# A change to a kernel

A Trainium2 kernel in Tile. Each change is traced through the code before it is run; then its result is given, and at the end why.

## The inputs

From the reference program:

~~~python
D_MODEL = 1024
BATCH = 1
SEQ = 256
DEPTH = 1
N_HEADS = 8
HEAD_DIM = 64
ATTN_WIDTH = N_HEADS * HEAD_DIM
MOBA_BLOCK = 256
MOBA_TOPK = 3
MOBA_Q_CHUNK = 64
POOL_WINDOWS = (2, 4, 8, 16)
POOL_GROUPS = len(POOL_WINDOWS)
POOL_WIDTH = D_MODEL // 2
POOL_GROUP_WIDTH = POOL_WIDTH // POOL_GROUPS
N_BRANCHES = 2
IN_WIDTH = 3 * ATTN_WIDTH + POOL_WIDTH + N_BRANCHES * D_MODEL
REL_BUCKETS = 32
REL_MAX_DIST = 128
N_EXPERT_GROUPS = 4
EXPERTS_PER_GROUP = 8
N_EXPERTS = N_EXPERT_GROUPS * EXPERTS_PER_GROUP
EXPERT_TOPK = 2
D_EXPERT = D_MODEL // 2
N_MOD = 6
EPS = 1e-6
NEG_INF = -1e30
V_DIM = 2 * HEAD_DIM
QK_WIDTH = N_HEADS * 2 * HEAD_DIM
ATTN_WIDTH_2 = N_HEADS * V_DIM
Q_BLOCK = 128
SUBLN_EPS = 1e-5
LRU_WIDTH = D_MODEL
LRU_BLOCKS = 16
LRU_BLOCK_W = LRU_WIDTH // LRU_BLOCKS
CONV_WIDTH = 4
LRU_C = 8.0
N_GROUPS = 4
N_EXPERTS_2 = N_GROUPS * EXPERTS_PER_GROUP
TOP_K_INNER = 2
EXPERT_FF = 512
ROUTER_BIAS_SCALE = 0.01
PLE_DIM = 256
NORM_EPS = 1e-6
def setup_inputs(seed=0):
    out = dict(first_inputs(seed))
    for name, value in second_inputs(seed + 1).items():
        if name != "x":
            out[name + "_2"] = value
    return out
def setup_inputs(seed=0):
    import zlib
    import numpy as np
    out = dict(_drawn_inputs(seed))
    spreads = {}
    factors = {'norm1_g': 3.501,
     'b_gate': 8.0,
     'b_router_group': 64.0,
     'b_router_expert': 11.591,
     'lam_q1_2': 14.945,
     'b_rg_2': 29.054,
     'b_ig_2': 8.0,
     'b_rt_group_2': 20.513,
     'b_rt_expert_2': 4.297,
     'g_ple_2': 6.898}
    for name, (base, spread) in spreads.items():
        noise = np.random.default_rng([zlib.crc32(name.encode()), seed]).standard_normal(out[name].shape)
        drawn = base * np.exp(spread * noise) if base else spread * noise
        out[name] = jnp.asarray(drawn.astype(out[name].dtype))
    for name, factor in factors.items():
        out[name] = (out[name] * factor).astype(out[name].dtype)
    return out
~~~

## The kernel

This version passes the check below. Parts that the changes do not touch are left out, as marked.

~~~python
import math
from contextlib import ExitStack
from itertools import islice
import numpy as np
import concourse.bass as bass
import concourse.tile as tile
from concourse import mybir
from concourse._compat import with_exitstack
F32 = mybir.dt.float32
F32R = mybir.dt.float32r
BF16 = mybir.dt.bfloat16
I32 = mybir.dt.int32
U32 = mybir.dt.uint32
AF = mybir.ActivationFunctionType
OP = mybir.AluOpType
X = mybir.AxisListType.X
PSUM = bass.MemoryType.PSUM
DRAM = bass.MemoryType.DRAM
P = 128
D = 1024
KC = D // P
T = 256
PIECE = 1024
PPC = 2
HALF = PIECE // 2
AHEAD = 4
CH = PIECE * PPC
NB8 = 20
NS = 3
NR = 36
E = 32
CAP = 64
XB = 4
NEG = -1e30
EPS = 1e-6
VEC = {}
def _vec_layout():
    o = 0
    for name, n in (("c", 8), ("b_ada", 48), ("norm1_g", 8), ("b_gate", 16), ("pool_scale", 4),
                    ("norm2_g", 8), ("norm_f_g", 8), ("g_mix", 8), ("b_conv", 8), ("w_conv", 32),
                    ("b_rg", 8), ("b_ig", 8), ("lru_lambda", 8), ("g_moe", 8), ("g_ple", 8),
                    ("g_final", 8), ("g_subln", 1), ("lam", 4)):
        VEC[name] = (o, n)
        o += n
    return o
NVEC = _vec_layout()
class Stream:
    def __init__(self, nc, pool, src, depth):
        self.nc, self.pool, self.src, self.depth = nc, pool, src, depth
        self.n = src.shape[0]
        self.tiles = {}
        self.next = 0
        self.pos = 0
    def floor(self, piece):
        c = piece // PPC
        while self.next < min(self.n, c + self.depth):
            t = self.pool.tile([P, CH], F32, tag="s8", name=f"ring{self.next}")
            self.nc.sync.dma_start(t, self.src[self.next])
            self.tiles[self.next] = t
            self.next += 1
    def at(self, piece, n=1):
        c, o = divmod(piece, PPC)
        assert o + n <= PPC
        return self.tiles[c][:, o * PIECE:(o + n) * PIECE]
    def take(self, n=1):
        i = self.pos
        self.pos += n
        return i
@with_exitstack
def two_blocks(ctx: ExitStack, tc: tile.TileContext, a, dbg=None):
    nc = tc.nc
    dbg = dbg or {}
    stop = dbg.get("stop")
    const = ctx.enter_context(tc.tile_pool(name="const", bufs=1))
    s8 = ctx.enter_context(tc.tile_pool(name="s8", bufs=NB8))
    q4 = ctx.enter_context(tc.tile_pool(name="q4", bufs=2))
    t2 = ctx.enter_context(tc.tile_pool(name="t2", bufs=7))
    t1 = ctx.enter_context(tc.tile_pool(name="t1", bufs=8))
    tiny = ctx.enter_context(tc.tile_pool(name="tiny", bufs=2))
    psy = ctx.enter_context(tc.tile_pool(name="psy", bufs=4, space=PSUM))
    pss = ctx.enter_context(tc.tile_pool(name="pss", bufs=4, space=PSUM))
    dram = ctx.enter_context(tc.tile_pool(name="dram", bufs=1, space=DRAM))
    ctx.enter_context(tc.manual_schedule())
    count = [0]
    def new(pool, shape, tag, dt=F32):
        count[0] += 1
        return pool.tile(shape, dt, tag=tag, name=f"{tag}_{count[0]}")
    def big(dt=F32):
        return new(s8, [P, KC, T], "s8", dt)
    def ybank():
        return new(psy, [P, 2, T], "y")
    def sbank(shape=(P, 512)):
        return new(pss, list(shape), "s")
# ... lines 94 to 97 left out
    def dump(name, src):
        if name in dbg:
            nc.gpsimd.dma_start(dbg[name], src)
    st = Stream(nc, s8, a["w_all"], NB8 - 8 - NS)
    vec = const.tile([P, NVEC], F32, name="vec")
    nc.sync.dma_start(vec, a["vec"])
    xT = big()
    nc.scalar.dma_start(xT, a["xT"])
    relb = const.tile([E, 8], F32, name="relb")
# ... lines 107 to 111 left out
    rbias = const.tile([P, 2, 36], F32, name="rbias")
    for i, n in enumerate(("rb1", "rb2")):
        src = a[n]
        nc.scalar.dma_start(rbias[:, i], bass.AP(tensor=src.tensor, offset=src.offset, ap=[[0, P], [1, 36]]))
    st.floor(0)
    def v(name, i=0, n=1):
        o = VEC[name][0]
        return vec[:, o + i:o + i + n]
    ident = const.tile([P, P], F32, name="ident")
    pool.memset(ident, 0.0)
    pool.affine_select(ident, ident, pattern=[[1, P]], compare_op=OP.not_equal, fill=1.0, base=0,
                       channel_multiplier=-1)
    flip = new(t1, [P, P], "t1")
    pool.memset(flip, 0.0)
    pool.affine_select(flip, flip, pattern=[[1, P]], compare_op=OP.not_equal, fill=1.0, base=1 - P,
                       channel_multiplier=1)
    mean = const.tile([P, KC, 2], F32, name="mean")
# ... lines 129 to 131 left out
    ones = const.tile([P, P], F32, name="ones")
    dve.memset(ones, 1.0)
    eps = const.tile([P, 2], F32, name="eps")
    dve.memset(eps[:, 0:1], EPS)
    dve.memset(eps[:, 1:2], 1e-5)
    before = const.tile([P, P], BF16, name="before")
    ones_b = const.tile([P, P], BF16, name="ones_b")
    dve.memset(ones_b, 1.0)
    pool.memset(before, 1.0)
    pool.affine_select(before, before, pattern=[[1, P]], compare_op=OP.is_gt, fill=0.0, base=0,
                       channel_multiplier=-1)
    causal = const.tile([P, T], F32, name="causal")
# ... lines 144 to 146 left out
    early = const.tile([P, 16], F32, name="early")
    pool.iota(early, pattern=[[1, 16]], base=1, channel_multiplier=0, allow_small_or_imprecise_dtypes=True)
    dve.reciprocal(early, early)
    islot = const.tile([P, XB, CAP], F32, name="islot")
    pool.iota(islot, pattern=[[T, XB], [1, CAP]], base=0, channel_multiplier=0,
              allow_small_or_imprecise_dtypes=True)
    slot = const.tile([P, T // CAP, E], F32, name="slot")
    for hh in range(2):
        pool.iota(slot[hh * CAP:(hh + 1) * CAP], pattern=[[CAP, T // CAP], [T, E]], base=0,
                  channel_multiplier=1, allow_small_or_imprecise_dtypes=True)
    erow = const.tile([P, E], F32, name="erow")
    pool.iota(erow, pattern=[[1, E]], base=0, channel_multiplier=0, allow_small_or_imprecise_dtypes=True)
    trow = const.tile([1, 2, E], BF16, name="trow")
    for i in range(2):
        dve.tensor_scalar(trow[:, i], erow[0:1], float(T), None, op0=OP.mult)
    down = const.tile([P, 4], F32, name="down")
    pool.iota(down, pattern=[[-1, 4]], base=4, channel_multiplier=0, allow_small_or_imprecise_dtypes=True)
    pow2 = const.tile([1, E], F32, name="pow2")
# ... lines 165 to 167 left out
    mod = const.tile([P, 48], F32, name="mod")
    warm = const.tile([P, 1], F32, name="warm")
    def table(func):
        act(warm, eps[:, 0:1], func)
    class Mean:
        def __init__(self, n=1):
            self.n = n
            self.ps = sbank([n, T])
        def add(self, sq, k):
            mm(self.ps, mean[:, k, 0:self.n], sq, start=(k == 0), stop=(k == KC - 1))
        def by_token(self):
            row = new(t1, [self.n, T], "t1")
            dve.tensor_copy(row, self.ps)
            tp = sbank([P, 2, self.n])
            for t in range(2):
                nc.tensor.transpose(tp[:, t], row[:, t * P:(t + 1) * P], ident[0:self.n, 0:self.n])
            return tp
    def square(src):
        sq = new(t1, [P, T], "t1")
        act(sq, src, AF.Square)
        return sq
    def rsqrt(src, e=0):
        r = new(tiny, [P, 2, 1], "rs")
        act(r, src, AF.Sqrt, bias=eps[:, e:e + 1])
        dve.reciprocal(r, r)
        return r
    def row_of(col):
        ps = sbank([P, T])
        for t in range(2):
            nc.tensor.transpose(ps[:, t * P:(t + 1) * P], col[:, t].to_broadcast([P, P]), ident)
        return ps
    def normed(h, cols, row, shift=None):
        ts = []
        def scaled(k):
            t = new(t1, [P, T], "t1")
            dve.scalar_tensor_tensor(t, xT[:, k], cols[:, k:k + 1], row, op0=OP.mult, op1=OP.mult)
            ts.append(t)
        scaled(0)
        for k in range(KC):
# ... lines 207 to 212 left out
            else:
                nc.scalar.copy(h[0][:, k], ts[k])
                (pool if k % 2 else dve).tensor_tensor(h[1][:, k], ts[k], h[0][:, k].bitcast(F32),
                                                       op=OP.subtract)
    def halves(h, l, src, scale=None):
        if scale is None:
            nc.scalar.copy(h, src)
            dve.tensor_tensor(l, src, h.bitcast(F32), op=OP.subtract)
        else:
            act(h, src, AF.Copy, scale=scale)
            dve.scalar_tensor_tensor(l, src, scale, h.bitcast(F32), op0=OP.mult, op1=OP.subtract)
    cut = {}
    def split(i, half):
        src = st.at(i)[:, half * HALF:(half + 1) * HALF]
        if half == 0:
            cut[i] = new(s8, [P, 2, 2, HALF], "s8", F32R)
        wh, wl = cut[i][:, half, 0], cut[i][:, half, 1]
        nc.scalar.copy(wh, src)
        dve.tensor_tensor(wl, src, wh.bitcast(F32), op=OP.subtract)
        return wh, wl
    def three(out, w, x, first, last):
        (wh, wl), (xh, xl) = w, x
        mm(out, wh, xh, start=first, stop=False, skip_group_check=True)
        mm(out, wh, xl, start=False, stop=False, skip_group_check=True)
        mm(out, wl, xh, start=False, stop=last, skip_group_check=True)
    back = []
    def tick():
        for g in list(back):
            if next(g, back) is back:
                back.remove(g)
    def drain():
        while back:
            tick()
    class Job:
        def __init__(self, n, prod, post=None, halved=True):
            self.i = st.take(n)
            self.n, self.prod, self.post, self.halved = n, prod, post, halved
    class Halves:
        def __init__(self, job, ready, ahead):
            self.job, self.ready, self.ahead = job, ready, ahead
        def __call__(self, half):
            self.ahead(self.job, half)
            return self.ready.pop((self.job, half))
    def run(jobs):
# ... lines 257 to 260 left out
        def ahead(job, half):
            n = where[job, half] + AHEAD if job else AHEAD
            while made[0] < min(n, len(units)):
                u = units[made[0]]
                ready[u] = split(u[0].i, u[1])
                made[0] += 1
        st.floor(jobs[0].i)
        ahead(None, 0)
        for n, j in enumerate(jobs):
            st.floor(j.i)
            j.prod(Halves(j, ready, ahead) if j.halved else st.at(j.i, j.n))
            if j.post:
                j.post()
            tick()
    def features(w, x, nk=KC, out=None, m=0):
        out = ybank()[:, 0] if out is None else out
        per = HALF // P
        for k in range(nk):
            half, o = divmod(m * nk + k, per)
            if o == 0 or k == 0 and m == 0:
                w.now = w(half)
            wh, wl = (t[:, o * P:(o + 1) * P] for t in w.now)
            three(out, (wh, wl), (x[0][:, k], x[1][:, k]), k == 0, k == nk - 1)
        return out
    def tokens(w, x, out, k0, width, first):
        per = HALF // width
        for half in range(2):
            wh, wl = w(half)
            for i in range(per):
                k = k0 + half * per + i
                c = slice(i * width, (i + 1) * width)
                for t in range(2):
                    s = slice(t * P, (t + 1) * P)
                    mm(out[t], x[0][:, k, s], wh[:, c], start=first(k, t), stop=False, skip_group_check=True)
                    mm(out[t], x[0][:, k, s], wl[:, c], start=False, stop=False, skip_group_check=True)
                    mm(out[t], x[1][:, k, s], wh[:, c], start=False, stop=(k == KC - 1), skip_group_check=True)
    def stats_later(m_acc, sq, k):
        def gen():
            yield
            m_acc.add(sq, k)
        back.append(gen())
    class Tokens:
        def __init__(self, wr):
            self.wr = wr
            self.tp = [[sbank() for q in range(2)] for t in range(2)]
            self.zq = new(psy, [P, 2, NR], "y")
            self.ss = new(tiny, [P, 2, 5], "ssq")
            self.rest = new(tiny, [P, 2], "rest")
        def chunk(self, k):
            q, i = divmod(k, 4)
            for t in range(2):
                nc.tensor.transpose(self.tp[t][q][:, i * P:(i + 1) * P], xT[:, k, t * P:(t + 1) * P], ident)
            for t in range(2):
                mm(self.zq[:, t], xT[:, k, t * P:(t + 1) * P], self.wr[:, k], start=(k == 0 and t == 0),
                   stop=(k == KC - 1), skip_group_check=True)
            if k % 2 or k == KC - 2:
                part = k // 2 if k < KC - 1 else 4
                c = slice((i - 1 if k % 2 and k < KC - 1 else i) * P, (i + 1) * P)
                for t in range(2):
                    junk = new(t1, [P, T], "t1")
                    act(junk[:, 0:c.stop - c.start], self.tp[t][q][:, c], AF.Square,
                        accum_out=self.ss[:, t, part:part + 1])
            if k == KC - 2:
                dve.tensor_reduce(self.rest, self.ss[:, :, 0:4], axis=X, op=OP.add)
                dve.tensor_scalar(self.rest, self.rest, 1.0 / D, EPS, op0=OP.mult, op1=OP.add)
        def later(self, k):
            def gen():
                yield
                self.chunk(k)
            back.append(gen())
        def root(self):
            r = new(tiny, [P, 2, 1], "rs")
            for t in range(2):
                act(r[:, t], self.ss[:, t, 4:5], AF.Sqrt, bias=self.rest[:, t:t + 1], scale=1.0 / D)
            dve.reciprocal(r, r)
            return r
    def moe(tok, gain, shift, rb, depth, late_jobs, hooks):
        def small(n, name):
            return new(tiny, [P, 2, n], name)
        def bc(x, n):
            return x.to_broadcast([P, 2, n])
        r = tok.root()
        cp = new(psy, [P, 3, E], "y")
        mm(cp[:, 0:2], ones_b[0:1, :], trow, start=True, stop=False, skip_group_check=True)
        z = new(t1, [P, 2, NR], "t1")
        for t in range(2):
            dve.scalar_tensor_tensor(z[:, t], tok.zq[:, t], r[:, t], rb, op0=OP.mult, op1=OP.add)
        h2h, h2l = (new(s8, [P, 2, D], "s8", F32R) for _ in range(2))
        turns = []
        for q in range(2):
            for t in range(2):
                s = slice(q * 512, (q + 1) * 512)
                act(h2h[:, t, s], tok.tp[t][q], AF.Copy, scale=r[:, t])
                turns.append((h2l[:, t, s], tok.tp[t][q], r[:, t], h2h[:, t, s].bitcast(F32)))
        table(AF.Exp)
        def low():
            out, tp, s, hi = turns.pop(0)
            dve.scalar_tensor_tensor(out, tp, s, hi, op0=OP.mult, op1=OP.subtract)
        zg = z[:, :, 0:4]
        gm = small(1, "gm")
        dve.tensor_reduce(gm, zg, axis=X, op=OP.max)
        go = small(4, "go")
        dve.tensor_tensor(go, zg, bc(gm, 4), op=OP.is_equal)
        dve.tensor_tensor(go, go, down[:, None, :].to_broadcast([P, 2, 4]), op=OP.mult)
        gf = small(1, "gf")
        dve.tensor_reduce(gf, go, axis=X, op=OP.max)
        dve.tensor_tensor(go, go, bc(gf, 4), op=OP.is_equal)
        dve.tensor_scalar(go, go, -NEG, NEG, op0=OP.mult, op1=OP.add)
        zm = new(t1, [P, 2, E], "t1")
        dve.tensor_tensor(zm.rearrange("p t (g e) -> p t g e", g=4),
                          z[:, :, 4:36].rearrange("p t (g e) -> p t g e", g=4),
                          go[:, :, :, None].to_broadcast([P, 2, 4, 8]), op=OP.add)
        m8 = small(8, "m8")
        i8 = new(tiny, [P, 2, 8], "i8", U32)
        for t in range(2):
            dve.max(m8[:, t], zm[:, t])
        for t in range(2):
            dve.max_index(i8[:, t], m8[:, t], zm[:, t])
        choice = new(tiny, [P, 2, 2, 1], "choice")
        dve.tensor_copy(choice.rearrange("p k t o -> p t (k o)"), i8[:, :, 0:2])
        oh = new(t1, [P, 2, 2, E], "t1")
        dve.tensor_tensor(oh, erow[:, None, None, :].to_broadcast([P, 2, 2, E]),
                          choice.to_broadcast([P, 2, 2, E]), op=OP.is_equal)
        both = new(t1, [P, 2, E], "t1", BF16)
        dve.tensor_tensor(both, oh[:, 0], oh[:, 1], op=OP.add)
        for i, w, t in ((0, before, 0), (1, before, 1), (1, ones_b, 0), (2, ones_b, 0), (2, ones_b, 1)):
            mm(cp[:, i], w, both[:, t], start=False, stop=True, skip_group_check=True)
        low()
        dve.tensor_tensor(oh, oh, cp[:, None, 0:2, :].to_broadcast([P, 2, 2, E]), op=OP.mult)
        keys = new(tiny, [P, 2, 2, 1], "keys")
        dve.tensor_reduce(keys, oh, axis=X, op=OP.add)
        def onehots(n, ncap, base, to=None):
            kb = keys
            if base:
                kb = to["kb"] if to else new(tiny, [P, 2, 2, 1], "kb")
                dve.tensor_scalar(kb, keys, float(-base), None, op0=OP.add)
            g = to["g"] if to else new(t2, [P, 2, n * ncap], "t2", F32R)
            for t in range(2):
                eq = to["eq"][:, :, 0:n * ncap] if to else new(t2, [P, 2, n * ncap], "t2")
                eq = eq.rearrange("p k (a b) -> p k a b", a=n)
                dve.tensor_tensor(eq, islot[:, None, :n, :ncap].to_broadcast([P, 2, n, ncap]),
                                  kb[:, :, t, :, None].to_broadcast([P, 2, n, ncap]), op=OP.is_equal)
                dve.tensor_tensor(g[:, t].rearrange("p (a b) -> p a b", a=n), eq[:, 0], eq[:, 1], op=OP.add)
            return g
        def gather(g, xg, ks, n, ps=None):
            ps = sbank() if ps is None else ps
            ps = ps[:, 0:len(ks) * n].rearrange("p (k n) -> p k n", n=n)
            for i, k in enumerate(ks):
                for t in range(2):
                    for h in (h2h, h2l):
                        mm(ps[:, i], h[:, t, k * P:(k + 1) * P], g[:, t], start=(t == 0 and h is h2h),
                           stop=(t == 1 and h is h2l), skip_group_check=True)
            for i, k in enumerate(ks):
                b = shift[:, k:k + 1] if shift is not None else None
                if k % 2 == 0:
                    act(xg[:, k], ps[:, i], AF.Copy if b is None else AF.Identity, scale=gain[:, k:k + 1],
                        **({} if b is None else {"bias": b}))
                elif b is None:
                    dve.tensor_scalar(xg[:, k], ps[:, i], gain[:, k:k + 1], None, op0=OP.mult)
                else:
                    dve.tensor_scalar(xg[:, k], ps[:, i], gain[:, k:k + 1], b, op0=OP.mult, op1=OP.add)
        def gate_up(xg, s, gu, k, between=None):
            ps = k["gu"]
            for c in range(KC):
                if c == 5 and between:
                    between()
                w = gu(c)
                for j in range(2):
                    mm(ps[j * CAP:(j + 1) * CAP], xg[:, c, s], w[:, j * 512:(j + 1) * 512],
                       start=(c == 0), stop=(c == KC - 1), skip_group_check=True)
        def silu(k):
            ps = k["gu"]
            act(k["sg"], ps[:, 0:T], AF.Silu)
            dve.tensor_tensor(k["ac"], k["sg"], ps[:, T:], op=OP.mult)
        def turn(k):
            for i in range(2):
                nc.tensor.transpose(k["tp"][:, i * P:(i + 1) * P], k["ac"][:, i * P:(i + 1) * P], ident)
            nc.scalar.copy(k["at"][:, 0], k["tp"][:, 0:P])
            dve.tensor_copy(k["at"][:, 1], k["tp"][:, P:2 * P])
        def selector(e, b, k):
            sc = slot[:, b, e:e + 1]
            eq = k["eq"]
            dve.tensor_scalar(eq, keyrow, sc, None, op0=OP.is_equal)
            dve.tensor_tensor(k["pk"], eq[:, 0], eq[:, 1], op=OP.add)
            dve.scalar_tensor_tensor(eq, keyrow, sc, wrow, op0=OP.is_equal, op1=OP.mult, accum_out=k["ws"])
        def project(dn, k):
            ps = k["dn"]
            for i in range(2):
                for j in range(2):
                    w = dn(2 * j + i)
                    for m in range(2):
                        mm(ps[m * CAP:(m + 1) * CAP], k["at"][:, i, j * CAP:(j + 1) * CAP],
                           w[:, m * 512:(m + 1) * 512], start=(i == 0 and j == 0), stop=(i == 1 and j == 1),
                           skip_group_check=True)
            halves(k["yh"], k["yl"], ps, k["ws"])
        def combine(k, first):
            for i in range(4):
                for half in ("yh", "yl"):
                    for m in range(2):
                        c = 4 * m + i
                        s = slice(m * CAP, (m + 1) * CAP)
                        mm(y[c // 2][:, c % 2], k[half][s, i * P:(i + 1) * P], k["pk"][s],
                           start=(first and half == "yh" and c % 2 == 0), stop=False, skip_group_check=True)
        ov = new(q4, [P, 2, 512], "q4", F32R)
        xa = new(q4, [P, 1024], "q4")
        extra = {"xg": xa[:, 0:512].rearrange("p (k c) -> p k c", k=KC), "yh": ov[:, 0], "yl": ov[:, 1]}
        ats = [x.rearrange("p (i n) -> p i n", i=2) for x in (xa[:, 512:768], xa[:, 768:1024], new(t1, [P, T], "t1"))]
        extra["g"] = new(t1, [P, 2, CAP], "t1", F32R)
        extra["pk"] = new(t1, [P, T], "t1", F32R)
        extra["ws"] = new(tiny, [P, 1], "wsx")
        extra["kb"] = new(tiny, [P, 2, 2, 1], "kbx")
        first = []
        for e in range(E):
            if e in late_jobs:
                late_jobs[e] = late_jobs[e]()
            first.append(st.take(12))
        xgs = {}
        def batch(b):
            xgs[b] = (big(), onehots(XB, CAP, b * XB * T))
        def part(b, q):
            xg, g = xgs[b]
            gather(g, xg, [2 * q, 2 * q + 1], XB * CAP)
        batch(0)
        while turns:
            low()
        for q in range(4):
            part(0, q)
        keyrow, wrow = new(t2, [P, 2, T], "t2"), new(t2, [P, 2, T], "t2")
        def rows(src, r, copy):
            rp = sbank([P, 2, T])
            for j in range(2):
                for t in range(2):
                    nc.tensor.transpose(rp[:, j, t * P:(t + 1) * P], src[:, j, t].to_broadcast([P, P]), ident)
            copy(r, rp)
        over = new(tiny, [1, 4], "over", I32)
        for i in range(2):
            ob = new(tiny, [1, E], "ob")
            dve.scalar_tensor_tensor(ob, cp[0:1, 2], float((i + 1) * CAP), pow2, op0=OP.is_gt, op1=OP.mult)
            of = new(tiny, [1, 2], "of")
            dve.tensor_reduce(of, ob.rearrange("p (a b) -> p a b", a=2), axis=X, op=OP.add)
            dve.tensor_copy(over[:, 2 * i:2 * i + 2], of)
        rows(keys, keyrow, nc.scalar.copy)
        ge = small(4, "ge")
        dve.tensor_tensor(ge, zg, bc(gm, 4), op=OP.subtract)
        act(ge, ge, AF.Exp)
        ed = small(1, "ed")
        dve.tensor_tensor(ed, m8[:, :, 1:2], m8[:, :, 0:1], op=OP.subtract)
        act(ed, ed, AF.Exp)
        table(AF.Silu)
        gs = small(1, "gs")
        dve.tensor_reduce(gs, ge, axis=X, op=OP.add)
        ws2 = new(tiny, [P, 2, 2, 1], "ws2")
        w1 = ws2[:, 0]
        dve.tensor_scalar(w1, ed, 1.0, None, op0=OP.add)
        dve.tensor_tensor(w1, w1, gs, op=OP.mult)
        dve.reciprocal(w1, w1)
        dve.tensor_tensor(ws2[:, 1], w1, ed, op=OP.mult)
        regs = [nc.values_load(over[0:1, i:i + 1], min_val=0, max_val=65535) for i in range(4)]
        y = [ybank() for _ in range(4)]
        late = None
        st.depth = depth
        for e in range(E):
            p0 = first[e]
            if e == E - 2:
                st.depth = min(depth, NB8 - 8 - NS)
            if e in hooks:
                hooks[e]()
            if e in late_jobs:
                run(late_jobs[e])
            st.floor(p0)
            if e == E - 1:
                table(AF.Sqrt)
            gu = lambda k: st.at(p0 + k)
            dn = lambda f: st.at(p0 + KC + f)
            b, i = divmod(e, XB)
            k = {"eq": new(t2, [P, 2, T], "t2"), "pk": new(t1, [P, T], "t1", F32R),
                 "ws": new(tiny, [P, 1], "ws"), "gu": sbank(), "sg": new(t1, [P, T], "t1"),
                 "ac": new(t1, [P, T], "t1"), "e": e}
            k["tp"] = sbank()
            k["at"] = new(t1, [P, 2, P], "t1")
            k["dn"] = sbank()
            def other(b):
                return {**k, **extra, "at": ats[b - 1]}
            def more_in(b):
                x = other(b)
                onehots(1, CAP, e * T + b * CAP, x)
                for q in range(4):
                    gather(x["g"], x["xg"], [2 * q, 2 * q + 1], CAP, x["tp"])
                gate_up(x["xg"], slice(0, CAP), gu, x)
                silu(x)
                turn(x)
            def more_out(b):
                x = other(b)
                selector(e, b, x)
                project(dn, x)
                combine(x, False)
            def beyond(f):
                w, bit = divmod(e, 16)
                with tc.If(((regs[w] >> bit) & 1) == 1):
                    f(1)
                    with tc.If(((regs[2 + w] >> bit) & 1) == 1):
                        f(2)
                        f(3)
            beyond(more_in)
            gate_up(xgs[b][0], slice(i * CAP, (i + 1) * CAP), gu, k,
                    (lambda: rows(ws2, wrow, nc.scalar.copy)) if e == 0 else None)
            st.floor(p0 + KC)
            if i == 0 and b + 1 < E // XB:
                batch(b + 1)
            selector(e, 0, k)
            silu(k)
            if b + 1 < E // XB:
                part(b + 1, i)
            turn(k)
            if e:
                beyond(more_out)
            if late:
                combine(late, False)
            k["yh"], k["yl"] = new(t2, [P, 512], "t2", F32R), new(t2, [P, 512], "t2", F32R)
            project(dn, k)
            if e == 0:
                combine(k, True)
                beyond(more_out)
            late = k if e else None
        combine(late, False)
        return y
    c32 = const.tile([P, KC, 32], F32, name="c32")
    act(v("c", 0, 8), v("c", 0, 8), AF.Silu)
    dve.tensor_copy(c32, v("c", 0, 8)[:, :, None].to_broadcast([P, KC, 32]))
    ms = Mean()
    for k in range(KC):
        ms.add(square(xT[:, k]), k)
    r1 = rsqrt(ms.by_token())
    bp = sbank()
    relb8 = const.tile([E, 8], F32, name="relb8")
    dve.tensor_scalar(relb8, relb, 8.0, None, op0=OP.mult)
    mm(bp[0:8, 0:384], relb8, onehot, start=True, stop=True)
    brow = new(t2, [8, 384], "t2")
    dve.tensor_copy(brow[:, 0:T], bp[0:8, 0:T])
    dve.memset(brow[:, T:384], 8.0 * NEG)
    bd = dram.tile([8, 384], F32, name="bd")
    nc.gpsimd.dma_start(bd, brow)
    bsrc = bd[:]
    flipped = new(s8, [P, 8, T], "s8")
    nc.gpsimd.dma_start(flipped, bass.AP(tensor=bsrc.tensor, offset=bsrc.offset, ap=[[1, P], [384, 8], [1, T]]))
    toep = new(s8, [P, 8, T], "s8")
    ada_ps = {}
    def ada_jobs(b):
        def prod(k):
            def f(w):
                if k == 0:
                    ada_ps[b] = sbank()
                for j in range(4):
                    mm(ada_ps[b][32 * j:32 * j + 32], c32[:, k], w[:, j * 512:(j + 1) * 512],
                       start=(k == 0), stop=(k == KC - 1), skip_group_check=True)
            return f
        def post():
            rows = new(t2, [P, 512], "t2")
            dve.tensor_copy(rows, ada_ps[b])
            tp = sbank()
            for i in range(4):
                nc.tensor.transpose(tp[:, i * P:(i + 1) * P], rows[:, i * P:(i + 1) * P], ident)
            o = VEC["b_ada"][0] + 16 * b
            dve.tensor_tensor(mod[:, 16 * b:16 * b + 16].rearrange("p (j i) -> p i j", i=4),
                              tp.rearrange("p (i j r) -> p i j r", i=4, j=4)[:, :, :, 0],
                              vec[:, o:o + 16].rearrange("p (j i) -> p i j", i=4), op=OP.add)
        for k in range(KC):
            yield Job(2, prod(k), post if k == KC - 1 else None, halved=False)
    run(list(ada_jobs(0)))
    shift1, scale1, gate1, shift2, scale2, gate2 = (mod[:, 8 * i:8 * i + 8] for i in range(6))
    gs1 = const.tile([P, 8], F32, name="gs1")
    dve.scalar_tensor_tensor(gs1, scale1, 1.0, v("norm1_g", 0, 8), op0=OP.add, op1=OP.mult)
    h = (big(F32R), big(F32R))
    normed(h, gs1, row_of(r1), shift1)
    dump("h1h", h[0].bitcast(F32))
    dump("h1l", h[1].bitcast(F32))
    qk = new(s8, [P, 2, 4, T], "s8")
    vu = new(q4, [P, 2, 512], "q4")
    po = new(s8, [P, 2, 4, T], "s8", F32R)
    oo = new(s8, [P, 2, 4, T], "s8", F32R)
    poolw = packa[:, 0:512].rearrange("p (g d) -> p g d", g=4)
    jobs = []
    def pool_branch(g, ups):
        w = (2, 4, 8, 16)[g]
        ue = new(t2, [P, 272], "t2")
        pool.memset(ue[:, 0:16], 0.0)
        nc.scalar.copy(ue[:, 16:272], ups)
        cur, lo, sh = ue, 0, 1
        while sh < w:
            nx = new(t2, [P, 272], "t2")
            lo += sh
            pool.tensor_tensor(nx[:, lo:272], cur[:, lo:272], cur[:, lo - sh:272 - sh], op=OP.add)
            cur = nx
            sh *= 2
        d = new(t1, [P, T], "t1")
        dve.scalar_tensor_tensor(d, cur[:, 16:272], 1.0 / w, ue[:, 16:272], op0=OP.mult, op1=OP.subtract)
        dve.tensor_tensor(cur[:, 16:16 + w], cur[:, 16:16 + w], early[:, 0:w], op=OP.mult)
        dve.tensor_tensor(d[:, 0:w], cur[:, 16:16 + w], ue[:, 16:16 + w], op=OP.subtract)
        yield
        pp = sbank([P, T])
        mm(pp, poolw[:, g], d, start=True, stop=True)
        yield
        halves(po[:, 0, g], po[:, 1, g], pp, v("pool_scale", g))
    def u_job(g):
        s = {}
        def prod(w):
            s["ps"] = features(w, h)
        return Job(1, prod, lambda: back.append(pool_branch(g, s["ps"])))
    def qk_job(i, m):
        s = {}
        def prod(w):
            s["ps"] = features(w, h)
        def post():
            (nc.scalar.copy if m % 2 else dve.tensor_copy)(qk[:, i, m], s["ps"])
            if i == 1:
                unflip(m)
        return Job(1, prod, post)
    vps = []
    def v_job(q):
        def prod(w):
            if q == 0:
                vps.extend([sbank(), sbank()])
            tokens(w, h, vps, 2 * q, 512, lambda k, t: k == 0)
        def post():
            nc.scalar.copy(vu[:, 0], vps[0])
            dve.tensor_copy(vu[:, 1], vps[1])
            back.append(attention1())
        return Job(1, prod, post if q == 3 else None)
    def scores(qa, ka, bias):
        out = []
        for i in range(2):
            r = slice(64 * i, 64 * i + 64)
            ps = sbank([P, 384])
            mm(ps[:, 0:P], qa[r, 0:P], ka[r, 0:P], start=True, stop=True, skip_group_check=True)
            mm(ps[:, P:384], qa[r, P:T], ka[r, :], start=True, stop=True, skip_group_check=True)
            out.append(ps)
        yield
        es = []
        mns, sms = new(tiny, [P, 2, 2], "mn"), new(tiny, [P, 2, 2], "sm")
        for i in range(2):
            lg = new(t2, [P, 384], "t2")
            mn, sm = mns[:, i], sms[:, i]
            bi = bias(i)
            for t, s, bs in ((0, slice(0, P), bi[:, P:T]), (1, slice(P, 384), bi)):
                dve.tensor_tensor_reduce(lg[:, s], out[i][:, s], bs, -0.125, 3e38, op0=OP.add, op1=OP.min,
                                         accum_out=mn[:, t:t + 1])
                act(lg[:, s], lg[:, s], AF.Exp, bias=mn[:, t:t + 1], scale=-1.0, accum_out=sm[:, t:t + 1])
            es.append((lg, sm))
        yield
        return es
    def turned(lg):
        tp = sbank([P, 384])
        nc.tensor.transpose(tp[:, 0:P], lg[:, 0:P], ident)
        nc.tensor.transpose(tp[:, P:T], lg[:, P:T], ident)
        nc.tensor.transpose(tp[:, T:384], lg[:, T:384], ident)
        return tp
    def attention1():
        for pr in range(4):
            es = yield from scores(qk[:, 0, pr], qk[:, 1, pr], lambda i: toep[:, 2 * pr + i])
            for lg, sm in es:
                r = new(tiny, [P, 2], "rc")
                dve.reciprocal(r, sm)
                dve.tensor_scalar(lg[:, 0:P], lg[:, 0:P], r[:, 0:1], None, op0=OP.mult)
                dve.tensor_scalar(lg[:, P:384], lg[:, P:384], r[:, 1:2], None, op0=OP.mult)
            yield
            pts = []
            for i, (lg, sm) in enumerate(es):
                tp = turned(lg)
                pt = new(t2, [P, 384], "t2")
                (nc.scalar.copy if i else dve.tensor_copy)(pt, tp)
                pts.append(pt)
            yield
            ps = sbank([P, T])
            for i, pt in enumerate(pts):
                r = slice(64 * i, 64 * i + 64)
                c = slice((2 * pr + i) * 64, (2 * pr + i) * 64 + 64)
                mm(ps[r, :], vu[:, 0, c], pt[:, 0:T], start=True, stop=False, skip_group_check=True)
                mm(ps[r, P:T], vu[:, 1, c], pt[:, T:384], start=False, stop=True, skip_group_check=True)
            halves(oo[:, 0, pr], oo[:, 1, pr], ps)
            yield
    def unflip(q):
        fp = ybank()
        mm(fp, flip, flipped[:, 2 * q:2 * q + 2], start=True, stop=True)
        (nc.scalar.copy if q % 2 else dve.tensor_copy)(toep[:, 2 * q:2 * q + 2], fp)
    jobs += [u_job(g) for g in range(4)]
    jobs += [qk_job(0, m) for m in range(4)] + [qk_job(1, m) for m in range(4)]
# ... lines 747 to 749 left out
    def branch_jobs(col, src, last):
        for m in range(0, KC, 2):
            s = {}
            def prod_b(w, s=s, m=m):
                if last and m == 0:
                    drain()
                s["y"] = ybank()
                for i in range(2):
                    features(w, (src[:, 0], src[:, 1]), nk=4, out=s["y"][:, i], m=i)
            def prod_z(w, s=s, i=0):
                if i == 0:
                    s["z"] = ybank()
                features(w, h, out=s["z"][:, i])
            def post(s=s, m=m):
                if not mixed:
                    mixed.append(big())
                if last and not mixh:
                    mixh.extend([big(F32R), big(F32R)])
                for i in range(2):
                    g = new(t1, [P, T], "t1")
                    act(g, s["z"][:, i], AF.Sigmoid, bias=v("b_gate", col * 8 + m + i))
                    if not last:
                        dve.tensor_tensor(mixed[0][:, m + i], g, s["y"][:, i], op=OP.mult)
                    else:
                        dve.tensor_tensor(g, g, s["y"][:, i], op=OP.mult)
                        dve.tensor_tensor(g, g, mixed[0][:, m + i], op=OP.add)
                        halves(mixh[0][:, m + i], mixh[1][:, m + i], g)
            yield Job(1, lambda w, f=prod_z: f(w, i=0))
            yield Job(1, lambda w, f=prod_z: f(w, i=1))
            yield Job(1, prod_b, post)
    for b, col, src, last in ((1, 1, po, False), (2, 0, oo, True)):
# ... lines 781 to 786 left out
    gs2 = const.tile([P, 8], F32, name="gs2")
    def router1():
        dve.scalar_tensor_tensor(gs2, scale2, 1.0, v("norm2_g", 0, 8), op0=OP.add, op1=OP.mult)
        t = new(t2, [P, KC, NR], "t2")
        dve.tensor_tensor(t, wr1, shift2[:, :, None].to_broadcast([P, KC, NR]), op=OP.mult)
        s = new(tiny, [P, NR], "sw")
        dve.tensor_reduce(s, t.rearrange("p k r -> p r k"), axis=X, op=OP.add)
        dve.tensor_tensor(wr1, wr1, gs2[:, :, None].to_broadcast([P, KC, NR]), op=OP.mult)
        ps = sbank([P, NR])
        mm(ps, ones, s, start=True, stop=True)
        dve.tensor_tensor(rbias[:, 0], rbias[:, 0], ps, op=OP.add)
    def out_job(m, gate, after):
        def prod(w):
            if m == 0:
                st.depth = NB8 - 3 - NS
                table(AF.Sqrt)
                router1()
                acc["tok"] = Tokens(wr1)
            acc[m] = features(w, mixh)
        def post():
            if gate is not None:
                dve.scalar_tensor_tensor(xT[:, m], acc[m], gate[:, m:m + 1], xT[:, m], op0=OP.mult, op1=OP.add)
            else:
                dve.tensor_tensor(xT[:, m], acc[m], xT[:, m], op=OP.add)
            acc["tok"].later(m)
# ... lines 812 to 821 left out
    lam = const.tile([P, 4], F32, name="lam")
    gsub = const.tile([P, 1], F32, name="gsub")
    sp = const.tile([P, 2, 8], F32, name="sp")
    gg = const.tile([P, 8], F32, name="gg")
# ... lines 826 to 869 left out
    normed(h, gg, row_of(r2))
    rowx = new(t1, [P, T], "t1")
    nc.scalar.copy(rowx, row_of(r1))
    def new_x():
        for k in range(KC):
            dve.scalar_tensor_tensor(xT[:, k], xT[:, k], v("norm_f_g", k), rowx, op0=OP.mult, op1=OP.mult)
            yield
# ... lines 877 to 888 left out
    def conv_gates(m, ps):
# ... lines 890 to 894 left out
        pool.memset(xr[:, 0:3], 0.0)
        nc.scalar.copy(xr[:, 3:T + 3], ps)
        xc = new(t1, [P, T], "t1")
        dve.tensor_scalar(xc, xr[:, 0:T], v("w_conv", m), v("b_conv", m), op0=OP.mult, op1=OP.add)
        for j in range(1, 4):
# ... lines 900 to 911 left out
    def scan(half):
        rg, u = lru["rg"], lru["u"]
        for i in range(4):
            m = 4 * half + i
            act(u[:, i], rg[:, 0, i], AF.Tanh, scale=sp[:, 0, m:m + 1])
            act(rg[:, 0, i], rg[:, 0, i], AF.Exp, scale=sp[:, 1, m:m + 1])
            a2 = new(t1, [P, T], "t1")
            pool.tensor_tensor(a2, rg[:, 0, i], rg[:, 0, i], op=OP.mult)
            dve.scalar_tensor_tensor(u[:, i], a2, 1.0, u[:, i], op0=OP.add, op1=OP.mult)
# ... lines 921 to 928 left out
    def xr_job(m):
        s = {}
        def prod(w):
            s["ps"] = features(w, h)
        return Job(1, prod, lambda: back.append(conv_gates(m, s["ps"])))
    def gr_job(m):
        s = {}
        def prod(w):
            s["ps"] = features(w, h)
        def post():
            g = new(t1, [P, T], "t1")
            if m % 4 == 0:
                drain()
            act(g, s["ps"], AF.Gelu_apprx_tanh)
            dve.tensor_tensor(g, g, lru["h", m // 4][:, 1, m % 4], op=OP.mult)
            halves(lr[0][:, m], lr[1][:, m], g)
        return Job(1, prod, post)
    o_all = new(s8, [P, 2, 8, P], "s8")
    ss = const.tile([P, 2, 8], F32, name="ss")
    def head(hd, qkt, vt, i):
        es = yield from scores(qkt[:, i], qkt[:, 2 + i], lambda c: causal)
        (e0, s0), (e1, s1) = es
        r = new(tiny, [P, 4], "rc4")
# ... lines 952 to 958 left out
        tp = turned(e0)
        at = new(t2, [P, 384], "t2")
        (nc.scalar.copy if hd % 2 else dve.tensor_copy)(at, tp)
        yield
        ps = sbank([P, 2, P])
        c = slice(i * P, (i + 1) * P)
        mm(ps[:, 0], at[:, 0:P], vt[:, 0, c], start=True, stop=True, skip_group_check=True)
        mm(ps[:, 1], at[:, P:T], vt[:, 0, c], start=True, stop=False, skip_group_check=True)
        mm(ps[:, 1], at[:, T:384], vt[:, 1, c], start=False, stop=True, skip_group_check=True)
        for t in range(2):
            junk = new(t1, [P, P], "t1")
            act(junk, ps[:, t], AF.Square, accum_out=ss[:, t, hd:hd + 1])
        dve.tensor_copy(o_all[:, :, hd], ps)
        yield
    def pair_jobs(pr):
        s = {}
        def prod(w, n):
            if n == 0:
                s["qk"] = new(q4, [P, 4, T], "q4")
            s["ps"] = features(w, h)
        def post(n):
            (nc.scalar.copy if n % 2 else dve.tensor_copy)(s["qk"][:, n], s["ps"])
        def prod_v(w, q):
            if q == 0:
                s["vp"] = ybank()
            tokens(w, h, [s["vp"][:, t] for t in range(2)], 4 * q, T, lambda k, t: k == 0 and t == 0)
        def post_v():
            vt = new(t2, [P, 2, T], "t2")
            dve.tensor_copy(vt, s["vp"])
            back.extend(head(2 * pr + i, s["qk"], vt, i) for i in range(2))
        return ([Job(1, lambda w, n=n: prod(w, n), lambda n=n: post(n)) for n in range(4)]
                + [Job(1, lambda w: prod_v(w, 0)), Job(1, lambda w: prod_v(w, 1), post_v)])
    for half in range(2):
        jobs += [xr_job(4 * half + m) for m in range(4)]
# ... lines 993 to 998 left out
    def scale_heads():
        drain()
        r = new(tiny, [P, 2, 8], "ssr")
        act(r, ss, AF.Sqrt, bias=eps[:, 1:2], scale=1.0 / P)
        dve.reciprocal(r, r)
        for t in range(2):
            for hd in range(8):
                dve.tensor_scalar(o_all[:, t, hd], o_all[:, t, hd], r[:, t, hd:hd + 1], None, op0=OP.mult)
    def turn_heads():
        obr["h"] = (big(F32R), big(F32R))
        for q in range(4):
            tp = sbank([P, 2, T])
            for i in range(2):
                for t in range(2):
                    nc.tensor.transpose(tp[:, i, t * P:(t + 1) * P], o_all[:, t, 2 * q + i], ident)
            c = slice(2 * q, 2 * q + 2)
            halves(obr["h"][0][:, c], obr["h"][1][:, c], tp, gsub)
    def mix_jobs(src, last):
        out = []
        for m in range(KC):
            s = {}
            def prod_z(w, s=s):
                s["y"] = ybank()
                features(w, h, out=s["y"][:, 1])
            def prod_b(w, s=s):
                features(w, src(), out=s["y"][:, 0])
            def post(s=s, m=m):
                if m == 0:
                    if not last:
                        mix2["m"] = big()
                    else:
                        mix2["h"] = (big(F32R), big(F32R))
                g = new(t1, [P, T], "t1")
                act(g, s["y"][:, 1], AF.Sigmoid)
                if not last:
# ... lines 1034 to 1043 left out
        return out
    jobs += mix_jobs(lambda: lr, False) + mix_jobs(lambda: obr["h"], True)
    pp = {}
    def load_second():
        st.depth -= 1
        pp["T"] = new(s8, [P, 2, T], "s8")
        nc.gpsimd.dma_start(pp["T"], a["pT"])
    def pp_job(i):
        def prod(w):
# ... lines 1053 to 1057 left out
            for j in range(4):
# ... lines 1059 to 1062 left out
                if j % 2:
                    (nc.scalar.copy if i else dve.tensor_copy)(pp["x"][:, m - 1:m + 1], acc["pp"])
        return Job(1, prod)
    wr2 = packb[:, 1024:1024 + KC * NR].rearrange("p (k r) -> p k r", k=KC)
    def out2_job(m):
        def prod(w):
            if m == 0:
                st.depth = NB8 - 3 - NS
                table(AF.Sqrt)
                dve.tensor_tensor(wr2, wr2, v("g_moe", 0, 8)[:, :, None].to_broadcast([P, KC, NR]), op=OP.mult)
                acc["tok"] = Tokens(wr2)
            acc[m] = features(w, mix2["h"])
        def post():
            dve.tensor_tensor(xT[:, m], acc[m], xT[:, m], op=OP.add)
            acc["tok"].later(m)
        return Job(1, prod, post)
# ... lines 1079 to 1082 left out
    if stop == "x3":
        return
    y = moe(acc["tok"], v("g_moe", 0, 8), None, rbias[:, 1], NB8 - 5, {30: lambda: [pp_job(0), pp_job(1)]},
            {27: load_second})
    ms = Mean()
# ... lines 1088 to 1092 left out
    dump("x4", xT)
    rowg = new(t1, [P, T], "t1")
    nc.scalar.copy(rowg, row_of(rsqrt(ms.by_token())))
    def gate_job(m):
        s = {}
        def prod(w):
            s["ps"] = features(w, h)
        def post():
            g = new(t1, [P, T], "t1")
            dve.tensor_tensor(g, s["ps"], rowg, op=OP.mult)
            act(g, g, AF.Sigmoid)
            dve.tensor_tensor(g, g, pp["x"][:, m], op=OP.mult)
            dve.tensor_tensor(xT[:, m], xT[:, m], g, op=OP.add)
            if m == 0:
                acc["ms"] = Mean()
            stats_later(acc["ms"], square(xT[:, m]), m)
# ... lines 1109 to 1116 left out
def _feat(w, cols, nk=KC):
    return w.reshape(nk, P, -1)[:, :, cols].transpose(1, 0, 2)
def _pieces(i):
    out = []
    def add(x):
        out.append(np.asarray(x, np.float32).reshape(P, -1))
    def tile_of(m, base=0):
        return slice(base + m * P, base + (m + 1) * P)
    wa = i["w_ada"][0]
    def ada(b, ks=range(KC)):
        for k in ks:
            add(wa[k * P:(k + 1) * P, 2048 * b:2048 * (b + 1)])
# ... lines 1129 to 1136 left out
    def branch(b, col, w):
        for m in range(0, KC, 2):
            add(_feat(wi, tile_of(m, 2048 + 1024 * col)))
            add(_feat(wi, tile_of(m + 1, 2048 + 1024 * col)))
            add(np.stack([_feat(w, tile_of(m + j), 4) for j in range(2)], 1))
            if m in (2, 6):
                ada(b, range(4) if m == 2 else range(4, 8))
# ... lines 1144 to 1147 left out
    def experts(wg, wu, wd, late):
        for e in range(E):
            if e in late:
                late[e]()
            g, u = (w[e].reshape(KC, P, 2, T) for w in (wg, wu))
            add(np.stack([g, u], 3).transpose(1, 0, 2, 3, 4))
            add(wd[e].reshape(4, P, D).transpose(1, 0, 2))
    experts(i["w_expert_gate"][0], i["w_expert_up"][0], i["w_expert_down"][0], {})
    w2 = i["w_in_2"][0]
    def pair(pr):
        for base in (0, 1024):
            for j in range(2):
                add(_feat(w2, tile_of(2 * pr + j, base)))
        for q in range(2):
            add(w2.reshape(KC, P, -1)[4 * q:4 * q + 4, :, 2048 + 256 * pr:2048 + 256 * (pr + 1)].transpose(1, 0, 2))
# ... lines 1163 to 1177 left out
    def ple():
        for q in range(2):
            add(np.stack([_feat(wp, tile_of(4 * q + j), 2) for j in range(4)], 1))
# ... lines 1181 to 1197 left out
def _cols(x):
    return np.asarray(x, np.float32).reshape(-1, P).T
def _buckets():
    n = np.arange(T)
    nf = np.maximum(n, 1).astype(np.float32)
    large = 16 + (np.log(nf / np.float32(16)) / np.float32(math.log(8.0)) * np.float32(16)).astype(np.int32)
    b = np.where(n < 16, n, np.minimum(large, 31))
    out = np.zeros((E, 384), np.float32)
    for i in range(T):
        out[b[T - 1 - i], i] = 1.0
    return out
# ... lines 1209 to 1211 left out
    def put(name, x):
        o, n = VEC[name]
        vec[:x.shape[0], o:o + n] = x
# ... lines 1215 to 1239 left out
def kernel(**inputs):
# ... lines 1241 to 1244 left out
    args = {k: nc.dram_tensor(f"in_{k}", x.shape, mybir.dt.from_np(x.dtype), kind="ExternalInput").ap()
            for k, x in arrays.items()}
    args["out"] = nc.dram_tensor("out_0_dram", (P, KC, T), F32, kind="ExternalOutput").ap()
# ... lines 1248 to 1253 left out
~~~

## The check

Each version is built for the chip and then run in the instruction-level simulator with its race detector on. The run must end, and the outputs must be finite and agree with the reference within bounds. A version can fail by a data race, a semaphore race, a deadlock, NaN or inf, wrong values, a read of memory that it has not written, or a refusal by the build. The simulator fills memory that was never written with NaN and refuses most reads of bytes that still belong to an earlier tile. Tile gives a tile its slot at its first write; tiles of one tag take their slots in the order in which the code first writes them, while other ready work may be reordered; a deadlock over slots is found when the kernel is built. The race detector takes semaphore waits and drains, with what follows from them, as order. Queue order serves between TensorE's matmuls and transposes, except in the row-tile case below; on another engine it does not order a compute instruction's write after an earlier compute instruction's read, whatever the distance. It also counts as data races, when nothing orders them, two engines on one PSUM bank and 32-partition quadrant, reads included; two matmuls from different row tiles of one tiling mode into one bank and quadrant; and two Pool instructions in which different Q7 cores both read or both write the same 16 partitions, the cores being counted from each operand's start partition. A wait on an engine's compute instruction covers its earlier compute instructions. Most reads of SBUF or PSUM bytes last written under another tensor's name are refused, padding included.

## Change 1, to the kernel above

~~~diff
--- before.py
+++ after.py
@@ -422,8 +422,8 @@
         def gate_up(xg, s, gu, k, between=None):
             ps = k["gu"]
             for c in range(KC):
-                if c == 5 and between:
-                    between()
+                if c in (between or {}):
+                    between[c]()
                 w = gu(c)
                 for j in range(2):
                     mm(ps[j * CAP:(j + 1) * CAP], xg[:, c, s], w[:, j * 512:(j + 1) * 512],
@@ -462,9 +462,7 @@
                         mm(y[c // 2][:, c % 2], k[half][s, i * P:(i + 1) * P], k["pk"][s],
                            start=(first and half == "yh" and c % 2 == 0), stop=False, skip_group_check=True)
         ov = new(q4, [P, 2, 512], "q4", F32R)
-        xa = new(q4, [P, 1024], "q4")
-        extra = {"xg": xa[:, 0:512].rearrange("p (k c) -> p k c", k=KC), "yh": ov[:, 0], "yl": ov[:, 1]}
-        ats = [x.rearrange("p (i n) -> p i n", i=2) for x in (xa[:, 512:768], xa[:, 768:1024], new(t1, [P, T], "t1"))]
+        extra = {"xg": new(q4, [P, KC, CAP], "q4"), "yh": ov[:, 0], "yl": ov[:, 1]}
         extra["g"] = new(t1, [P, 2, CAP], "t1", F32R)
         extra["pk"] = new(t1, [P, T], "t1", F32R)
         extra["ws"] = new(tiny, [P, 1], "wsx")
@@ -539,32 +537,28 @@
             k["tp"] = sbank()
             k["at"] = new(t1, [P, 2, P], "t1")
             k["dn"] = sbank()
-            def other(b):
-                return {**k, **extra, "at": ats[b - 1]}
-            def more_in(b):
-                x = other(b)
+            def more(b):
+                x = {**k, **extra, "gu": k["dn"]}
                 onehots(1, CAP, e * T + b * CAP, x)
                 for q in range(4):
                     gather(x["g"], x["xg"], [2 * q, 2 * q + 1], CAP, x["tp"])
+                selector(e, b, x)
                 gate_up(x["xg"], slice(0, CAP), gu, x)
                 silu(x)
                 turn(x)
-            def more_out(b):
-                x = other(b)
-                selector(e, b, x)
                 project(dn, x)
                 combine(x, False)
-            def beyond(f):
+            def beyond():
                 w, bit = divmod(e, 16)
                 with tc.If(((regs[w] >> bit) & 1) == 1):
-                    f(1)
+                    more(1)
                     with tc.If(((regs[2 + w] >> bit) & 1) == 1):
-                        f(2)
-                        f(3)
-            beyond(more_in)
+                        more(2)
+                        more(3)
             gate_up(xgs[b][0], slice(i * CAP, (i + 1) * CAP), gu, k,
-                    (lambda: rows(ws2, wrow, nc.scalar.copy)) if e == 0 else None)
-            st.floor(p0 + KC)
+                    {3: beyond} if e else {5: lambda: rows(ws2, wrow, nc.scalar.copy)})
+            if e:
+                st.floor(p0 + KC)
             if i == 0 and b + 1 < E // XB:
                 batch(b + 1)
             selector(e, 0, k)
@@ -572,15 +566,13 @@
             if b + 1 < E // XB:
                 part(b + 1, i)
             turn(k)
-            if e:
-                beyond(more_out)
             if late:
                 combine(late, False)
             k["yh"], k["yl"] = new(t2, [P, 512], "t2", F32R), new(t2, [P, 512], "t2", F32R)
             project(dn, k)
             if e == 0:
                 combine(k, True)
-                beyond(more_out)
+                beyond()
             late = k if e else None
         combine(late, False)
         return y
~~~

### Trace

1. The diff, hunk by hunk.
- `gate_up`: `between` becomes a dict from c to a callable.
- Extras: `xa` (q4, 4 KiB) becomes `xg` of `[P, KC, CAP]` (q4, 2 KiB). `ats` goes, and with it one t1 tile.
- `more_in`/`more_out` merge into `more`. Its "gu" is now `k["dn"]` and its "at" is `k["at"]`.
- For e >= 1, `beyond` runs inside the main `gate_up` at c = 3. For e = 0 it runs only after `combine(k, True)`, and `rows(ws2, ...)` stays at c = 5.
- `st.floor(p0 + KC)` is skipped at e = 0.
- The two separate `beyond(more_out)` calls go.

2. Dict dispatch. The inner call `gate_up(x["xg"], slice(0, CAP), gu, x)` has `between=None`, so `c in (between or {})` is false for c = 0..7 and nothing recurses. At e = 0 only c = 5 fires; at e = 1, 17 and 31 only c = 3 fires. `beyond` is defined in the loop body above the call, so it closes over the current `k`.

3. Does the branch break the main partial sum? At e = 1, c = 0..2 have accumulated into `k["gu"]`; the branch then runs, and c = 3..7 continue with `start=False`. Inside the branch `gather` writes `x["tp"]`, `gate_up` and `project` write `k["dn"]`, and `combine` writes y. All are different tiles from `k["gu"]`, hence different banks. The Trainium skill's PSUM page says a `first_mm` clears bits only in its own bank and written quadrants, so the bits of `k["gu"]` survive. Silu's `ps` is the dict's "gu", so the extra silu reads `k["dn"]`.

4. `k["dn"]` serves two purposes in `more`. Order: `gate_up` fills partitions 0-63 and 64-127, `silu` reads columns 0:256 (ScalarE) and then 256:512 (VectorE, which needs `sg`). `turn` transposes `ac`, and `project` restarts the bank with `start=(i == 0 and j == 0)` per half. `project` needs `at`, which depends on `ac`, so every read of the gate result is finished. `halves(k["yh"], ...)` reads the bank, and the next `more(2)` or the main `project` overwrites it under Tile's tracking. All contractions here span 128 partitions, so no two row tiles meet in that bank.

5. Is `k["at"]` clobbered? At e >= 1 the main `turn(k)` comes after the branch, and rewrites both halves before `project(dn, k)`. At e = 0 the main `project` comes before `beyond()` and has read `at` already. `k["yh"]` exists by then, but `extra` comes later in `{**k, **extra, ...}` and supplies `ov`. `k["pk"]` and `k["ws"]` are likewise covered by `extra`.

6. Are `keyrow` and `wrow` written before `selector(e, b, x)`? `rows(keys, keyrow, ...)` precedes the loop. `wrow` is written at e = 0, c = 5, while the first `beyond` sits at the end of e = 0. `eq` is used by `onehots`, then rewritten whole by `selector`, and again by the main selector. No unwritten read arises.

7. y. At e = 0, `combine(k, True)` opens each bank at even c, and odd c find clear bits and overwrite. `beyond()` comes next with `first` false. At e = 1 the branch adds to opened banks. At e >= 2 it adds before `combine(late, False)`; both sums are commutative. Row half m = 0 always writes y[0..1], and m = 1 y[2..3], so row tiles keep to their own banks.

8. Are the down weights present inside the branch at c = 3, before `st.floor(p0 + KC)`? `st.floor(p0)` issues chunks up to p0//2 + depth. Down pieces p0+8..p0+11 reach at most p0//2 + 6. The second call has depth 15, then 14 after `load_second`, and 9 from e = 30. All exceed 6. The first call's depth is in lines not shown; at e = 0 without the floor the same depth question applies, and nothing printed makes it small.

9. Slots of s8 (20), with depth 15. At e = 0: xT, h2h, h2l, xgs[0] and 15 ring tiles make 19; xgs[1] makes 20. Had the floor stayed at e = 0, four ring tiles would have needed gate chunks that the late `beyond` still reads; `if e:` avoids that. At e = 1 `st.floor(12 pieces on)` wants six new chunks, and all six of e = 0 have been read earlier in the code. At e = 4, the branch and c = 3..7 finish with the four gate chunks before `st.floor(p0 + KC)` reuses them; xgs[0] ended at e = 3, so xgs[2] fits. At e = 27 one ring place is given to `pp["T"]`. No cycle.

10. Slots of t1 (8). At e >= 1, first-write order is sg, ac, at in the branch, then pk. Live: extra g, extra pk, pk(e-1), sg, ac, at, pk(e): 7. At e = 0: sg, ac, at, then extra g and pk: 5. This is lower than before.

11. Slots of t2 (7). At i = 0 for e >= 4: keyrow, wrow, late yh and yl, eq, g, and one batch eq make 7. The second batch eq waits for the first, freed by the preceding add. `combine(late)` frees yh/yl before new ones. At e = 0, eq is now first written after the batch, and the peak is 6 in `beyond`.

12. Slots of pss (4). At e >= 1: gu, tp, dn (now taken in the branch), and the part's `sbank`: exactly 4, with the next gu taking gu(e)'s slot, freed by `silu(k)`, or another. The dn(e-1) bank was read by `halves` earlier in the code. At e = 0: gu, rows, part, tp fill 4; rows has been copied before dn. gu is not kept for the late branch. Pool q4 has xg and ov in its two slots, and tiny's `wsx` and `kbx` are one tile each.

13. Operands. `extra["xg"][:, k]` is `[P, CAP]`, as is `ps[:, i]`. Its matmul slice `xg[:, c, 0:64]` is fp32 like the weights. GpSimd touches nothing new, and no SBUF grows.

14. Parts of `run` and the hidden job code are left out and unaltered by the diff. Weighing: the riskiest access is the branch reusing `k["dn"]` as gate bank in the middle of an open `k["gu"]` sum; it closes on `"gu": k["dn"]`, a separate bank that the main `project` restarts. The next risk, ring slots at e = 0, closes on `if e:`. The forecast is that the version passes, with residual doubt over slot order through conditional blocks.

Verdict before the run: it passes the check (chance of passing: 85 in 100).

### Result

The version passed the check.

## Why change 1 passed

A near version deadlocked:

~~~text
DeadlockException: Deadlock detected!
Tile ring64_2557 (needed by I-2558, InstDMACopy from kernel.py::58) is waiting for a slot of tag 's8' of pool 's8' (bufs=20); all of that tag's slots are held by ring48_1953, ring49_1959, ring50_1965, ring51_1971, ring52_1985, ring53_2035, ring54_2037, ring55_2039, ring56_2041, ring57_2043, ring58_2080, ring59_2156, ring60_2232, ring61_2520, ring62_2522, ring63_2555, s8_1_85, s8_251_2327, s8_252_2328, s8_269_2372.
If the tiles on a line above must be live at the same time, raise bufs= for their tag or give some of them another tag.
  line 1239, in kernel: with tile.TileContext(nc) as tc:
~~~

From that version to this one:

~~~diff
--- before.py
+++ after.py
@@ -558,5 +558,6 @@
             gate_up(xgs[b][0], slice(i * CAP, (i + 1) * CAP), gu, k,
                     {3: beyond} if e else {5: lambda: rows(ws2, wrow, nc.scalar.copy)})
-            st.floor(p0 + KC)
+            if e:
+                st.floor(p0 + KC)
             if i == 0 and b + 1 < E // XB:
                 batch(b + 1)
~~~

The place most easily broken is the s8 ring at e = 0. The gate chunks of that expert are now read again by the late `beyond()`, after `combine(k, True)`.

The near version's message fits this. Its slots hold ring48 to ring63 (16), `s8_1_85` and three more s8 tiles, likely xT, `h2h`, `h2l` and `xgs[0]`: 16 + 4 = 20. Likely `st.floor(p0)` had fetched up to ring62 (15 chunks from ring48), and `st.floor(p0 + KC)` four chunks on asks for ring63 to ring66. Ring63 takes the one free slot. Ring64 needs a chunk of ring48 to ring51 released, and those are last read by the `beyond()` that the code writes later.

`if e:` skips that call. `xgs[1]` takes the twentieth slot, and `st.floor(p0)` at e = 1 fetches six chunks once the six of e = 0 are done with. For e >= 1 the branch runs at c = 3, before the floor, so the call is safe.

In the earlier passing kernel the same floor was protected because `beyond(more_in)`, the only extra reader of gate chunks, preceded `gate_up` at every e; `more_out` read only down chunks.

The deciding rule is from the message and the code: a slot is released only after its tile's last reader, and a need that must be met before that reader can run deadlocks at build when no other slot of the tag can come free.

On a chip. No chip run of this version is shown, and a pass in the simulator leaves that open.

The trace in hindsight. The forecast was right. Step 9 decided it, naming the e = 0 ring and the line `if e:`. Its count is off: "four ring tiles would have needed gate chunks" is three (ring64 to ring66), since ring63 took the free slot; `xgs[1]` would be the fourth tile short.

Step 11 is false in "the peak is 6 in `beyond`": there `keyrow`, `wrow`, the batch g and eq make 4, as `combine(k, True)` has already read yh and yl; 6 is reached at `project`.

Step 8 left the first call's depth open, as it is set in lines not shown; the message's ring numbers fit 15. The pass also settles the doubt in step 14 over slot order through conditional blocks.

To carry over. When a conditional reader of ring chunks is moved later, recount at that iteration the slots that the next prefetch needs against the chunks still awaiting that reader; a prefetch written before the reader can deadlock.
